# A change to a kernel

A Trainium2 kernel in raw Bass. Each change is traced through the code before it is run; then its result is given, and at the end why.

## The inputs

From the reference program:

~~~python
D_MODEL = 1024
BATCH = 1
SEQ = 256
DEPTH = 1
ATT_HEAD_DIM = 128
ATT_HEADS = 8
ATT_WIDTH = ATT_HEADS * ATT_HEAD_DIM
MOBA_BLOCK = 256
MOBA_TOPK = 3
MOBA_QCHUNK = 64
REL_BUCKETS = 32
REL_MAX_DIST = 2048
MLSTM_HEADS = 4
MLSTM_WIDTH = D_MODEL
MLSTM_HEAD_DIM = MLSTM_WIDTH // MLSTM_HEADS
MLSTM_CHUNK = 64
QKV_BLOCK = 4
CONV_WIDTH = 4
MIX_WIDTH = ATT_WIDTH + MLSTM_WIDTH
IN_COLS = 4 * ATT_WIDTH + 2 * MLSTM_WIDTH
RMS_EPS = 1e-6
LN_EPS = 1e-5
_first_inputs = first_inputs
_narrow_inputs = first_inputs
CHUNK = 64
Q_BLOCK = 128
HEAD_DIM = 64
N_DIFF_HEADS = 4
N_SB_HEADS = 8
DIFF_WIDTH = N_DIFF_HEADS * 2 * HEAD_DIM
SB_WIDTH = N_SB_HEADS * HEAD_DIM
MIX_WIDTH_2 = DIFF_WIDTH + SB_WIDTH
IN_WIDTH = 3 * MIX_WIDTH_2
D_FF = 4 * D_MODEL
ROPE_THETA = 10000.0
NORM_EPS = 1e-6
N_MOD = 6
DEPTH_3 = 2
MEM_LEN = 256
MEM_HEADS = 4
MEM_WIDTH = MEM_HEADS * HEAD_DIM
MIX_WIDTH_3 = D_MODEL
CONV_CH = MIX_WIDTH_3 - MEM_WIDTH
CONV_WIDTH_3 = 31
SWA_Q_HEADS = 12
WINDOW = 128
def setup_inputs(seed=0):
    out = dict(first_inputs(seed))
    for name, value in second_inputs(seed + 1).items():
        if name != "x":
            out[name + "_2"] = value
    for name, value in third_inputs(seed + 2).items():
        if name != "x":
            out[name + "_3"] = value
    return out
def setup_inputs(seed=0):
    import zlib
    import numpy as np
    out = dict(_drawn_inputs(seed))
    spreads = {}
    factors = {'mix_norm_g_2': 6.391,
     'lambda_q1_2': 3.499,
     'lambda_k1_2': 3.386,
     'lambda_k2_2': 3.326,
     'diff_subln_g_2': 3.196,
     'ffn_norm_g_2': 3.861,
     'mem_norm_g_3': 2.861,
     'mem_k_norm_g_3': 4.863,
     'cv_memq_norm_g_3': 5.591,
     'sw_k_norm_g_3': 2.979,
     'sw_memq_norm_g_3': 6.935}
    for name, (base, spread) in spreads.items():
        noise = np.random.default_rng([zlib.crc32(name.encode()), seed]).standard_normal(out[name].shape)
        drawn = base * np.exp(spread * noise) if base else spread * noise
        out[name] = jnp.asarray(drawn.astype(out[name].dtype))
    for name, factor in factors.items():
        out[name] = (out[name] * factor).astype(out[name].dtype)
    return out
~~~

## The kernel

This version passes the check below. Parts that the changes do not touch are left out, as marked.

~~~python
from contextlib import ExitStack
import numpy as np
import concourse.bass as bass
from concourse import mybir
F32 = mybir.dt.float32
F32R = mybir.dt.float32r
I32 = mybir.dt.int32
ALU = mybir.AluOpType
ACT = mybir.ActivationFunctionType
AX = mybir.AxisListType.X
P = 128
S = 256
NT = S // P
D = 1024
KC = D // P
# ... lines 16 to 20 left out
CONV, CONVW = 768, 31
# ... lines 22 to 42 left out
FFN = {"ff": ffn_order(("ff1",), "ff2", FF2 // 256), "dn": ffn_order(("gate", "up"), "down", FFD // 256)}
# ... lines 44 to 46 left out
SPLIT_SLOTS = 3
# ... lines 48 to 99 left out
    at, out, n = {}, [], 0
    for k, a in parts.items():
        at[k] = (n, n + a.shape[1])
# ... lines 103 to 107 left out
        self.name, self.sem, self.val, self.base = name, sem, val, base
# ... lines 109 to 128 left out
    def sig(self, name, *key, by=1):
        self.n[name] = self.n.get(name, 0) + by
        self.seen[(name,) + key] = self.n[name]
        return Signal(name, self.sem(name), self.value(name, self.n[name]), self.n[name])
    def at(self, name, *key):
        v = self.known.seen[(name,) + key] if self.known else 1
        return self.sem(name), self.value(name, v)
# ... lines 136 to 143 left out
    def bank(self, *key):
        return self.number(*key) % 4
    def fill(self, pe, *key):
        n = self.n
        self.seen[key] = n
        self.n += 1
        if n >= 4:
            name = f"drained{n % 4}"
            pe.wait_ge(self.c.sem(name), self.c.value(name, n // 4))
        return n % 4
# ... lines 154 to 158 left out
    def full(self, *key):
        n = self.number(*key)
        name = f"filled{n % 4}"
        return self.c.sem(name), self.c.value(name, n // 4 + 1)
    def free(self, *key):
        n = self.number(*key)
        name = f"drained{n % 4}"
        self.c.n[name] = max(self.c.n.get(name, 0), n // 4 + 1)
        return Signal(name, self.c.sem(name), self.c.value(name, n // 4 + 1), n // 4 + 1)
    def emptied(self, *key):
        n = self.number(*key)
        name = f"drained{n % 4}"
        return self.c.sem(name), self.c.value(name, n // 4 + 1)
# ... lines 172 to 175 left out
    def free(self, key, signal):
        n = self.number[key]
        self.freed[n] = (signal.name, signal.base)
# ... lines 179 to 204 left out
def program(nc, A, out, const_at, known=None, upto=9):
    c = Count(known[0] if known else None)
    J = Jobs(c, known[1] if known else None)
    W = Stream(c, known[2] if known else None)
    ctx = ExitStack()
    with ctx:
        c.make = lambda name: ctx.enter_context(nc.semaphore(name))
# ... lines 212 to 217 left out
        def C(name, n=0):
            a, b = const_at[name]
            v = consts[:, a:b]
            return v.rearrange("p (a b) -> p a b", a=n) if n else v
        ident, ones = C("ident"), C("ones")
        ring = sb("ring", RING, PIECE)
        xres = sb("xres", NT, D)
        nrm = sb("nrm", NT, D)
        wide = sb("wide", D)
        vcol = sb("vcol", 4, P)
        st = sb("st", 64)
# ... lines 229 to 231 left out
        aT = sb("aT", 512)
# ... lines 233 to 245 left out
        modc = sb("modc", 32)
# ... lines 247 to 252 left out
        with ExitStack() as phase:
            def sa(name, *shape):
                return phase.enter_context(nc.sbuf_tensor(name, [P, *shape], F32))
# ... lines 256 to 261 left out
        with ExitStack() as phase:
            def sp_(name, *shape, dt=F32R):
                return phase.enter_context(nc.sbuf_tensor(name, [P, *shape], dt))
# ... lines 265 to 271 left out
        with ExitStack() as phase:
            def se(name, *shape, dt=F32):
                return phase.enter_context(nc.sbuf_tensor(name, [P, *shape], dt))
            w_hi, w_lo = se("w_hi", SPLITS, PIECE // 2, dt=F32R), se("w_lo", SPLITS, PIECE // 2, dt=F32R)
            with ExitStack() as inner:
                def sf(name, *shape, dt=F32R):
                    return inner.enter_context(nc.sbuf_tensor(name, [P, *shape], dt))
# ... lines 279 to 284 left out
            eact = se("eact", 2, 512)
# ... lines 286 to 291 stand in the diff
            v = arena[:, unit * 1024 + off:unit * 1024 + off + n]
# ... lines 293 to 304 left out
        mix2 = U(12, 8, S)
        dlogit = U(9, 6, 512)
        gm, gf = U(15, D), U(14, D)
# ... lines 308 to 355 left out
        def vec(name, i=0):
            g, r = vat[name]
            if name == "cv_dw_w_3" and i >= 96:
                g, r, i = 3, 0, i - 96
            return vcol[:, g, r + i:r + i + 1]
# ... lines 361 to 474 left out
        def _(pe):
# ... lines 476 to 489 left out
            def done(last, *key):
                s = J.filled(*key)
                last.then_inc(s.sem, 1)
                return s
            def free(keys, signal):
                for k in keys:
                    W.free(k, signal)
            def turn(stage, src, n=KC):
                for q in range(n // 2):
                    b = J.fill(pe, stage, q)
                    for j in range(2):
                        for t in range(NT):
# ... lines 502 to 521 stand in the diff
                for t in range(NT):
# ... lines 523 to 556 left out
            def sum_rows(stage, name, n, mixT, ready=lambda k: None, ks=None, first=0, last_=None):
                last_ = n - 1 if last_ is None else last_
                for k in ks or range(n):
# ... lines 560 to 571 stand in the diff
# ... lines 572 to 601 left out
            def head_rms(stage, *qs):
                for q in qs:
                    pe.wait_ge(*c.at("squares", stage, q))
                    b = J.fill(pe, stage, q)
                    done(mm(ps[b][:, :], C("half"), hsq[:, q % 2, :], start=True, stop=True), stage, q)
# ... lines 607 to 609 left out
                done(nc.tensor.transpose(ps[b][:, 0:r], vrows[g][0:r, :], ident[0:r, 0:r]), "vec", g)
# ... lines 611 to 739 left out
            pe.wait_ge(*c.at("normed", "mlstm"))
            turn("mlstm", nrm)
# ... lines 742 to 749 stand in the diff
# ... lines 750 to 817 left out
            def ffn(stage):
                def split(hp):
                    pe.wait_ge(*c.at("ff_lo", stage, hp))
                    return w_hi[:, hp % SPLITS, :], w_lo[:, hp % SPLITS, :]
                def used(hp, last, job=None):
                    s = done(last, *job) if job else c.sig("ff_used", stage, hp)
                    if not job:
                        last.then_inc(s.sem, 1)
                    W.halves[stage, hp] = (s.name, s.base)
                n = FFN[stage][-1][1] + 1
                for p, (name, g) in enumerate(FFN[stage]):
                    rows = len(W.ffn_key(stage, p)) == 2
                    if rows:
                        pe.wait_ge(*c.at("f_ready", stage, g))
# ... lines 832 to 850 stand in the diff
                            hi, lo = split(hp)
                            hi, lo = (w.rearrange("p (k n) -> p k n", k=4) for w in (hi, lo))
                            for k in range(4):
                                kk = 4 * half + k
                                if p == 0 and kk % 2 == 0:
                                    pe.wait_ge(*c.at("h_split", {"ff": "ffn2", "dn": "cvf"}[stage], kk // 2))
# ... lines 857 to 862 left out
                    if (stage, name, g) == ("ff", "ff1", 12) and upto >= 3:
                        turn_memory()
# ... lines 865 to 872 stand in the diff
            turned("mem")
# ... lines 874 to 876 left out
            for t in range(NT):
                for k in range(KC):
# ... lines 879 to 893 stand in the diff
# ... lines 894 to 902 left out
            def cm_out(i):
                b = J.fill(pe, "cmO", i)
                for h in (2 * i, 2 * i + 1):
                    pe.wait_ge(*J.emptied("cmT", h))
                    m = 64 * (h % 2)
                    for t in range(NT):
                        for k in range(NT):
# ... lines 910 to 916 stand in the diff
            pe.wait_ge(*c.at("head_normed", "memk2", 0))
# ... lines 918 to 957 left out
            s = c.sig("piece_used", "cv", 3)
# ... lines 959 to 978 stand in the diff
                b = J.fill(pe, "swr", g)
                for x in range(2 * banks):
# ... lines 981 to 985 left out
            def rms_spread(g, banks):
                pe.wait_ge(*c.at("rms_rows", g))
                for y in range(banks):
                    b = J.fill(pe, "swb", g, y)
# ... lines 990 to 996 stand in the diff
            sw_project(1, 1)
# ... lines 998 to 1061 left out
                    pair_out(i - 3)
# ... lines 1063 to 1075 stand in the diff
            b = J.fill(pe, "slots")
# ... lines 1077 to 1101 left out
                def split(hp):
                    pe.wait_ge(*c.at(W.low_name(hp), hp))
                    return w_hi[:, hp % SPLITS, :], w_lo[:, hp % SPLITS, :]
# ... lines 1105 to 1156 left out
        def _(act):
            def do(ins, s=None):
                s = s or c.sig("act_step")
                ins.then_inc(s.sem, 1)
                act.wait_ge(s.sem, s.val)
# ... lines 1162 to 1183 left out
            def pair(buf, q):
                return buf[:, 2 * q:2 * q + 2, :].rearrange("p a b -> p (a b)")
# ... lines 1186 to 1199 left out
            def head_rms(stage, raws, q0=0):
                for q, raw in enumerate(raws, q0):
                    if q >= 2:
                        act.wait_ge(*J.full(stage, q - 2))
                    do(f(hsq[:, q % 2, :], raw, ACT.Square), c.sig("squares", stage, q))
                    act.wait_ge(*J.full(stage, q))
                    if q >= 2:
                        act.wait_ge(*c.at("head_normed", stage, q - 2))
                    do(f(rsw[:, q % 2, :], ps[J.bank(stage, q)][:, :], ACT.Sqrt, scale=1.0 / H64, bias=C("eps")[:, 0:1]),
                       J.free(stage, q))
# ... lines 1210 to 1229 left out
                    exps("b1", i, T384, i % 4)
# ... lines 1231 to 1252 left out
            for i in range(MH + 2):
                if i < MH:
                    act.wait_ge(*c.at("max_ready", "m", i))
                    for t, col, nk in T384:
                        x = logit[:, i % 4, col:col + nk * P]
                        do(f(x, x, ACT.Exp, bias=mcol[:, i, 2 + t:3 + t]))
# ... lines 1259 to 1269 stand in the diff
            def split_high(upto):
                for hp in range(split_at[0], upto):
                    key = SPLIT_KEYS[hp // 2]
                    if hp % 2 == 0:
                        act.wait_ge(*W.ready(key))
                    if hp >= SPLIT_SLOTS:
                        act.wait_ge(*W.split_used(hp - SPLIT_SLOTS))
# ... lines 1277 to 1282 stand in the diff
                if q == 1:
# ... lines 1284 to 1338 left out
            def ffn(stage, high, name_in, func):
                for p, (name, g) in enumerate(FFN[stage]):
                    high(2 * p + SPLITS + 1)
                    if name == name_in:
                        if g >= 2:
                            act.wait_ge(*c.at("f_ready", stage, g - 2))
# ... lines 1345 to 1355 stand in the diff
                for t in range(NT):
# ... lines 1357 to 1367 left out
            def taps(first, end):
                for n in range(first, end):
                    if n >= DIAGS:
                        act.wait_ge(*c.at("tap_used", n - DIAGS))
# ... lines 1372 to 1378 stand in the diff
            def gate(g):
                key = ("cvp", 3 + g)
                act.wait_ge(*J.full(*key))
# ... lines 1382 to 1401 left out
            act.wait_ge(*J.full("cvar"))
# ... lines 1403 to 1405 left out
            for k in range(CC):
                act.wait_ge(*c.at("conv_normed", k))
                do(f(mix3[:, k, :], cT[:, k, :], ACT.Silu, scale=vec("cv_ln_g_3", k), bias=vec("cv_ln_b_3", k)),
# ... lines 1409 to 1414 stand in the diff
            def sw_take(key, n, *parts):
                act.wait_ge(*J.full(*key))
                x = ps[J.bank(*key)]
                if n == 4:
                    act.wait_ge(*J.full("swr", 0))
                do(f(swsq[n % 4], x[:, :], ACT.Square), c.sig("sw_squares", n))
                for i, (dst, lo, cols, gain) in enumerate(parts):
                    do(f(dst, x[:, lo:lo + cols], ACT.Copy, scale=vec(gain)), J.free(*key) if i == len(parts) - 1 else None)
# ... lines 1423 to 1428 stand in the diff
                    sw_root(0)
# ... lines 1430 to 1434 left out
            for i in range(SW_PAIRS + SM_PAIRS + 2):
# ... lines 1436 to 1453 left out
                if i >= 2:
                    if i >= 4:
                        act.wait_ge(*J.full("aO", i - 4))
                    for h in (2 * i - 4, 2 * i - 3):
                        n = 384 if i - 2 < SW_PAIRS else 512
# ... lines 1459 to 1464 stand in the diff
            act.wait_ge(*c.at("rounds_ready"))
# ... lines 1466 to 1495 left out
        def _(dve):
            v = nc.vector
            def do(ins, s=None):
                s = s or c.sig("vec_step")
                ins.then_inc(s.sem, 1)
                dve.wait_ge(s.sem, s.val)
# ... lines 1502 to 1505 left out
            def bank(*key):
                dve.wait_ge(*J.full(*key))
                return ps[J.bank(*key)]
            def pair(buf, q):
                return buf[:, 2 * q:2 * q + 2, :].rearrange("p a b -> p (a b)")
            def flat(x):
                return x.rearrange("p a b -> p (a b)")
            def norm(stage, src, dst=nrm, before=lambda t: None):
                s0 = 4 * NORMS.index(stage)
                for t in range(NT):
                    before(t)
                    do(v.tensor_tensor_reduce(junk[:, :], src[:, t, :], src[:, t, :], 1.0, 0.0, ALU.mult, ALU.add,
                                              st[:, s0 + t:s0 + t + 1]), c.sig("squares_v", stage, t))
                for t in range(NT):
# ... lines 1520 to 1527 stand in the diff
                        do(v.tensor_scalar(dst[:, k0 + k, :], b[:, j * S:(j + 1) * S], gain(k), shift(k) if shift else None,
                                           ALU.mult, ALU.add if shift else ALU.bypass), J.free(stage, q) if j else None)
# ... lines 1530 to 1534 left out
                    do(v.tensor_scalar(x, b[:, 0:n], scale, None, ALU.mult), J.free(stage + "S", i))
                else:
                    do(v.scalar_tensor_tensor(x, b[:, 0:n], scale, bias, ALU.mult, ALU.add), J.free(stage + "S", i))
# ... lines 1538 to 1552 left out
            def head_normed(stage, raws, gain, q0=0):
                for q, raw in enumerate(raws, q0):
                    dve.wait_ge(*J.emptied(stage, q))
                    do(v.reciprocal(rsw[:, q % 2, :], rsw[:, q % 2, :]))
# ... lines 1557 to 1582 stand in the diff
                    for hp in range(at_[0], min(upto, 2 * len(FFN[stage]))):
# ... lines 1584 to 1586 left out
                        v.tensor_tensor(w_lo[:, hp % SPLITS, :], ring[:, W.place(key), lo:lo + PIECE // 2],
                                        w_hi[:, hp % SPLITS, :].bitcast(F32), ALU.subtract).then_inc(s.sem, 1)
# ... lines 1589 to 1631 left out
            do(v.tensor_copy(vcol[:, 0, 0:vload[0][0]], bank("vec", 0)[:, 0:vload[0][0]]), J.free("vec", 0))
# ... lines 1633 to 1733 left out
            for q in range(4):
                b = bank("mlstm", q)
                for j in range(2):
                    k = 2 * q + j
                    x = junk[:, j * S:(j + 1) * S]
                    do(v.tensor_scalar(x, xcT[:, k, :], vec("skip", k), None, ALU.mult))
# ... lines 1740 to 1752 stand in the diff
# ... lines 1753 to 1818 left out
            do(v.tensor_reduce(st[:, 44:52], junk[:, :].rearrange("p (a b) -> p a b", b=P), AX, ALU.add), c.sig("squares_v", "subln"))
# ... lines 1820 to 1822 left out
                do(v.tensor_tensor(x, x, spread(st[:, 52 + 4 * t:56 + 4 * t], P), ALU.mult), c.sig("normed", "subln") if t else None)
            for i in range(1, NSB // 2 + 2):
# ... lines 1825 to 1838 left out
                if i >= 2:
                    a = sbw[(i - 2) % 3][:, :, 384:768]
                    dve.wait_ge(*c.at("exp_done", "sb", i - 2))
# ... lines 1842 to 1848 stand in the diff
                if name == "ff1":
# ... lines 1850 to 1853 left out
                    if g == 8 and upto >= 3:
                        dve.wait_ge(c.sem("mem_in"), 16)
# ... lines 1856 to 1869 stand in the diff
                dve.wait_ge(*J.emptied("cvp", 3 + g))
# ... lines 1871 to 1932 left out
            for k in range(CC):
                v.tensor_tensor(cT[:, k, :], cT[:, k, :], lnw[:, 0, :], ALU.subtract).then_inc(c.sig("centred", k).sem, 1)
            dve.wait_ge(*J.emptied("cvar"))
            do(v.reciprocal(lnw[:, 1, :], lnw[:, 1, :]))
            for k in range(CC):
# ... lines 1938 to 1944 stand in the diff
                if name == "up":
                    x, b = ffa["dn"][:, g % 2, :], bank("up", g)
# ... lines 1947 to 1956 stand in the diff
                do(v.reciprocal(rms8[0:8, g, :], rms8[0:8, g, :]), c.sig("rms_rows", g))
# ... lines 1958 to 1967 left out
            for i in range(SW_PAIRS + SM_PAIRS + 3):
# ... lines 1969 to 1989 left out
                if 1 <= i <= SW_PAIRS + SM_PAIRS:
# ... lines 1991 to 1995 left out
                    for j in range(2):
                        for t, col, nk in T384 if p < SW_PAIRS else T512:
                            x = slog[:, (2 * p + j) % 6, col:col + nk * P]
# ... lines 1999 to 2008 stand in the diff
# ... lines 2009 to 2101 left out
            do(v.tensor_copy(mcol[:, 0, 0:1], ones[:, 0:1]), c.sig("x_ready", 5))
        @block.gpsimd
        def _(pool):
            g = nc.gpsimd
            def do(ins, s=None):
                s = s or c.sig("pool_step")
                ins.then_inc(s.sem, 1)
                pool.wait_ge(s.sem, s.val)
            def rstd(stage, src, dst, n, width, eps=RMS_EPS):
                do(g.tensor_scalar(dst, src, 1.0 / width, eps, ALU.mult, ALU.add))
                do(g.tensor_tensor(dst, dst, half_c[:, 0:n], ALU.pow), c.sig("rstd", *stage))
            def norm(stage):
                s0 = 4 * NORMS.index(stage)
                for t in range(NT):
                    pool.wait_ge(*c.at("squares_v", stage, t))
                    rstd((stage, t), st[:, s0 + t:s0 + t + 1], st[:, s0 + 2 + t:s0 + 3 + t], 1, D)
            pool.wait_ge(*c.at("exponent"))
            norm("pre")
            pool.wait_ge(*J.full("vm", 1, 1))
            for dst, col in ((gm, 2 * D), (gf, 5 * D)):
                pool.dma_start(dst, everywhere(A["ada_b_2"][:, col:col + D], D)).then_inc(c.sem("gates_bias_in"), 16)
            pool.wait_ge(*c.at("moments"))
# ... lines 2124 to 2156 stand in the diff
            n_rounds = pool.value_load(ridi[0:1, 15:16], min_val=NEXP, max_val=NROUND)
# ... lines 2158 to 2168 left out
X_READY = {"dn": 3, "so": 4}
NORMS = ["pre", "post1", "mix2", "ffn2", "mem", "final2", "cv", "cvf", "sw", "moe"]
# ... lines 2171 to 2178 left out
def build(core, inputs, upto=9):
    table, const_at = constants()
    known = None
    for _ in range(2):
# ... lines 2183 to 2186 left out
        for name, a in arrays.items():
            A[name] = nc.dram_tensor(f"in_{name}", a.shape, F32, kind="ExternalInput").ap()
# ... lines 2189 to 2197 left out
~~~

## The check

Each version is built for the chip and then run in the instruction-level simulator with its race detector on. The run must end, and the outputs must be finite and agree with the reference within bounds. A version can fail by a data race, a semaphore race, a deadlock, NaN or inf, wrong values, a read of memory that it has not written, or a refusal by the build. The simulator fills memory that was never written with NaN and refuses most reads of bytes that still belong to an earlier tile.

## Change 1, to the kernel above

~~~diff
--- before.py
+++ after.py
@@ -286,6 +286,7 @@
             hg_hi, hg_lo = se("hg_hi", KC, P, dt=F32R), se("hg_lo", KC, P, dt=F32R)
         ps = [ctx.enter_context(nc.psum_tensor(f"bank{i}", [P, 512], F32)) for i in range(4)]
         acc = [ctx.enter_context(nc.psum_tensor(f"sum{i}", [P, 512], F32)) for i in range(4)]
+        turner = [aT[:, t * P:(t + 1) * P] for t in range(NT)]
         relrow = nc.dram_tensor("relrow", (P, HEADS1, 511), F32, kind="Internal").ap()
         def U(unit, *dims, off=0):
             n = int(np.prod(dims))
@@ -502,20 +503,31 @@
                             last = nc.tensor.transpose(ps[b][:, j * S + t * P:j * S + (t + 1) * P],
                                                        src[:, t, (2 * q + j) * P:(2 * q + j + 1) * P], ident)
                     done(last, stage, q)
+            def turn_x(stage):
+                banks = [J.fill(pe, stage, q) for q in range(KC // 2)]
+                for t in range(NT):
+                    pe.wait_ge(*c.at("normed", stage, t))
+                    for k in range(KC):
+                        last = mm(ps[banks[k // 2]][:, k % 2 * S + t * P:k % 2 * S + (t + 1) * P], xres[:, t, k * P:(k + 1) * P], turner[t],
+                                  start=True, stop=True)
+                        if t == NT - 1 and k % 2:
+                            done(last, stage, k // 2)
             def turned(stage, n=4):
                 for q in range(n):
                     pe.wait_ge(*J.emptied(stage, q))
-            def proj_T(stage, w, c0, q, hT=hT):
+            def proj_T(stage, w, c0, q, hT=hT, fresh=None):
                 b = J.fill(pe, stage, q)
                 for j in range(2):
                     for k in range(KC):
+                        if fresh and j == 0 and k % 2 == 0:
+                            pe.wait_ge(*J.emptied(fresh, k // 2))
                         last = mm(ps[b][:, j * S:(j + 1) * S], w[k][:, c0 + j * P:c0 + (j + 1) * P], hT[:, k, :],
                                   start=(k == 0), stop=(k == KC - 1))
                 return done(last, stage, q)
-            def cols_T(stage, name, col, cols=512):
+            def cols_T(stage, name, col, cols=512, fresh=None):
                 w, keys = chunks(name, col, cols)
                 for q in range(cols // 256):
-                    s = proj_T(stage, w, q * 256, col // 256 + q)
+                    s = proj_T(stage, w, q * 256, col // 256 + q, fresh=None if q else fresh)
                 free(keys, s)
             def cols_tok(stage, name, col):
                 w, keys = chunks(name, col)
@@ -560,12 +572,12 @@
                     w = landed((name, k)).rearrange("p (k n) -> p k n", k=2)
                     ready(k)
                     for t in range(NT):
-                        for j in range(2):
-                            for h in range(2):
+                        for h in range(2):
+                            for j in range(2):
                                 last = mm(acc[2 * t + h][:, :], mixT[:, 2 * k + j, t * P:(t + 1) * P],
                                           w[:, j, h * 512:(h + 1) * 512], start=(k == first and j == 0), stop=(k == last_ and j == 1))
-                        if k == last_ and t == 0:
-                            last.then_inc(c.sig("sums0", stage).sem, 1)
+                            if k == last_ and t + h < 2:
+                                last.then_inc(c.sig("sums", stage, 2 * t + h).sem, 1)
                     s = c.sig("piece_used", stage, k)
                     last.then_inc(s.sem, 1)
                     free([(name, k)], s)
@@ -742,8 +754,7 @@
             b1_out(4, 5, 6, 7)
             if upto < 2:
                 return
-            pe.wait_ge(*c.at("normed", "mix2"))
-            turn("mix2", nrm)
+            turn_x("mix2")
             for x, col in enumerate((0, 512)):
                 split_cols("dqk", "w_in2", col, ((2 * x,), (2 * x + 1,)), False)
             for q in range(4):
@@ -832,19 +843,30 @@
                     else:
                         b = J.fill(pe, name, g)
                     if rows:
-                        for y in range(2 * NT):
-                            half, t = (y % 2, y // 2) if g == n - 1 else (y // 2, y % 2)
+                        if g == n - 1:
+                            for x in range(2 * NT):
+                                t, h = x // 2, x % 2
+                                for half in range(2):
+                                    hi, lo = split(2 * p + half)
+                                    tok = slice(half * S + t * P, half * S + (t + 1) * P)
+                                    for y, (a, w) in enumerate(((f_hi, hi), (f_hi, lo), (f_lo, hi))):
+                                        last = mm(acc[x][:, :], a[:, g % 4, tok], w[:, h * 512:(h + 1) * 512],
+                                                  start=False, stop=(half == 1 and y == 2))
+                                    if x == 3:
+                                        used(2 * p + half, last)
+                                if x < 3:
+                                    last.then_inc(c.sig("sums", stage, x).sem, 1)
+                            continue
+                        for half in range(2):
                             hp = 2 * p + half
                             hi, lo = split(hp)
-                            tok = slice(half * S + t * P, half * S + (t + 1) * P)
-                            for x, (a, w) in enumerate(((f_hi, hi), (f_hi, lo), (f_lo, hi))):
-                                for h in range(2):
-                                    last = mm(acc[2 * t + h][:, :], a[:, g % 4, tok], w[:, h * 512:(h + 1) * 512],
-                                              start=(g + half + x == 0), stop=(g == n - 1 and half == 1 and x == 2))
-                            if t == 1:
-                                used(hp, last)
-                            elif half == 1 and g == n - 1:
-                                last.then_inc(c.sig("sums0", stage).sem, 1)
+                            for t in range(NT):
+                                tok = slice(half * S + t * P, half * S + (t + 1) * P)
+                                for x, (a, w) in enumerate(((f_hi, hi), (f_hi, lo), (f_lo, hi))):
+                                    for h in range(2):
+                                        last = mm(acc[2 * t + h][:, :], a[:, g % 4, tok], w[:, h * 512:(h + 1) * 512],
+                                                  start=(g + half + x == 0), stop=False)
+                            used(hp, last)
                     else:
                         for half in range(2):
                             hp = 2 * p + half
@@ -865,8 +887,7 @@
             def turn_memory():
                 pe.wait_ge(*c.at("normed", "mem"))
                 turn("mem", nrm)
-            pe.wait_ge(*c.at("normed", "ffn2"))
-            turn("ffn2", nrm)
+            turn_x("ffn2")
             ffn("ff")
             if upto < 3:
                 return
@@ -879,15 +900,13 @@
                     last = mm(ps[b][:, t * 256:(t + 1) * 256], memT[:, k, t * P:(t + 1) * P], w[k][:, 256:512],
                               start=(k == 0), stop=(k == KC - 1))
             free(keys, done(last, "memv"))
-            head_rms("memk2", 0)
             def mem_attend(stage, qsrc):
                 attend(stage, MEMH, T512,
                        lambda h, t, dst, nk: mm(dst, qsrc[64 * (h % 2):64 * (h % 2) + 64, h // 2, t * P:(t + 1) * P],
                                                 memkT[64 * (h % 2):64 * (h % 2) + 64, h // 2, :], start=True, stop=True),
                        lambda h: lambda k: memv[:, k, h * 64:(h + 1) * 64], lambda h: (64 * (h % 2), 64))
-            pe.wait_ge(*c.at("normed", "cv"))
-            turn("cv", nrm)
-            turned("cv")
+            turn_x("cv")
+            head_rms("memk2", 0)
             def cm_scores(h):
                 b, m = J.fill(pe, "cmS", h), 64 * (h % 2)
                 for t in range(NT):
@@ -910,7 +929,7 @@
                             last = mm(ps[b][m:m + 64, t * P:(t + 1) * P], memv[:, k, h * 64:(h + 1) * 64],
                                       probT[:, h % 2, (2 * t + k) * P:(2 * t + k + 1) * P], start=(k == 0), stop=(k == 1))
                 done(last, "cmO", i)
-            cols_T("cvp", "cv_in", 2 * CONV, 256)
+            cols_T("cvp", "cv_in", 2 * CONV, 256, fresh="cv")
             cols_T("cvp", "cv_in", CONV, 256)
             head_rms("cvq2", 1)
             cols_T("cvp", "cv_in", 0, 256)
@@ -959,20 +978,17 @@
             last.then_inc(s.sem, 1)
             free([("cv_out", 3)], s)
             sum_rows("cv", "cv_out", 4, mix3, lambda k: pe.wait_ge(*c.at("conv_act", 2 * k + 1)), (0, 1, 2), 3, 2)
-            pe.wait_ge(*c.at("normed", "cvf"))
-            turn("cvf", nrm)
+            turn_x("cvf")
             ffn("dn")
             if upto < 4:
                 return
-            pe.wait_ge(*c.at("normed", "sw"))
-            turn("sw", nrm)
-            turned("sw")
-            def sw_project(g, q):
+            turn_x("sw")
+            def sw_project(g, q, fresh=None):
                 w = []
                 for h in range(2):
                     v = landed(("sw_in", g, h)).rearrange("p (k n) -> p k n", k=4)
                     w += [v[:, k, :] for k in range(4)]
-                s = proj_T("swp", w, q * 256, 2 * g + q)
+                s = proj_T("swp", w, q * 256, 2 * g + q, fresh=fresh)
                 if q:
                     free([("sw_in", g, h) for h in range(2)], s)
             def rms_rows(g, banks):
@@ -990,7 +1006,7 @@
                     for j in range(2):
                         last = mm(ps[b][:, j * S:(j + 1) * S], C("rows8", 4)[0:8, 2 * y + j, :], rms8[0:8, g, :], start=True, stop=True)
                     done(last, "swb", g, y)
-            sw_project(0, 0)
+            sw_project(0, 0, fresh="sw")
             sw_project(0, 1)
             sw_project(1, 0)
             rms_rows(0, 2)
@@ -1063,13 +1079,13 @@
             sw_out(3)
             if upto < 5:
                 return
-            pe.wait_ge(*c.at("normed", "moe"))
-            turn("moe", nrm)
-            turned("moe")
+            turn_x("moe")
             pe.wait_ge(c.sem("rw_in"), 16)
             b = J.fill(pe, "router")
             for t in range(NT):
                 for k in range(KC):
+                    if t == 0 and k % 2 == 0:
+                        pe.wait_ge(*J.emptied("moe", k // 2))
                     last = mm(ps[b][:, t * 8:t * 8 + 8], hT[:, k, t * P:(t + 1) * P], rw[:, k, :], start=(k == 0), stop=(k == KC - 1))
             done(last, "router")
             pe.wait_ge(*c.at("selected"))
@@ -1259,11 +1275,33 @@
                     do(f(mcol[:, i, 6:8], mcol[:, i, 4:6], ACT.Exp, scale=-1.0), c.sig("exp_done", "m", i))
                 if 1 <= i <= MH:
                     probs_T("m", i - 1, T384, "mO")
-            for t in range(NT):
-                act.wait_ge(*(c.at("piece_used", "b1", 7) if t else c.at("sums0", "b1")))
-                for h in range(2):
-                    do(f(logit[:, 2 * t + h, :], acc[2 * t + h][:, :], ACT.Square, accum_out=st[:, 4 + 2 * t + h:5 + 2 * t + h]),
-                       c.sig("squares", "post1", t) if h else None)
+            def root(stage, t):
+                s0 = 4 * NORMS.index(stage)
+                act.wait_ge(*c.at("squares_v", stage, t))
+                do(f(st[:, s0 + 2 + t:s0 + 3 + t], st[:, s0 + t:s0 + t + 1], ACT.Sqrt, scale=1.0 / D, bias=C("eps")[:, 0:1]), c.sig("root", stage, t))
+            def gains(stage, gain):
+                for q in (1, 3):
+                    act.wait_ge(*J.full(stage, q))
+                    for j in range(2):
+                        k = 2 * q + j
+                        do(f(hT[:, k, :], ps[J.bank(stage, q)][:, j * S:(j + 1) * S], ACT.Copy, scale=gain(k)), J.free(stage, q) if j else None)
+            def high_gains(stage, gain, shift=None, hi=hT_hi):
+                for q in range(KC // 2):
+                    act.wait_ge(*J.full(stage, q))
+                    for j in range(2):
+                        k = 2 * q + j
+                        s = c.sig("h_high", stage, q) if j else None
+                        if shift:
+                            do(f(hi[:, k, :], ps[J.bank(stage, q)][:, j * S:(j + 1) * S], ACT.Identity, scale=gain(k), bias=shift(k)), s)
+                        else:
+                            do(f(hi[:, k, :], ps[J.bank(stage, q)][:, j * S:(j + 1) * S], ACT.Copy, scale=gain(k)), s)
+            for x in range(2 * NT):
+                act.wait_ge(*(c.at("piece_used", "b1", 7) if x == 3 else c.at("sums", "b1", x)))
+                do(f(logit[:, x, :], acc[x][:, :], ACT.Square, accum_out=st[:, 4 + x:5 + x]), c.sig("squares", "post1", x // 2) if x % 2 else None)
+                if x % 2:
+                    t = x // 2
+                    act.wait_ge(*c.at("post1_sum", t))
+                    do(f(st[:, 40 + t:41 + t], st[:, 4 + 2 * t:5 + 2 * t], ACT.Sqrt, scale=1.0 / D, bias=C("eps")[:, 0:1]), c.sig("root", "post1", t))
             if upto < 2:
                 return
             split_at = [0]
@@ -1277,6 +1315,10 @@
                     lo = (hp % 2) * (PIECE // 2)
                     go(f(d_hi[:, hp % SPLIT_SLOTS, :], ring[:, W.place(key), lo:lo + PIECE // 2], ACT.Copy), c.sig("d_hi", hp))
                 split_at[0] = upto
+            split_high(SPLIT_SLOTS)
+            for t in range(NT):
+                root("mix2", t)
+            high_gains("mix2", lambda k: modc[:, 8 + k:9 + k], lambda k: modc[:, k:k + 1], dT_hi)
             split_high(7)
             for q in range(4):
                 copy(qraw[:, q, :], ("dqk", q))
@@ -1345,11 +1387,18 @@
                         copy(ffa[stage][:, g % 2, :], (name, g), func=func)
             high = high_parts("ff")
             high(SPLITS)
+            for t in range(NT):
+                root("ffn2", t)
+            high_gains("ffn2", lambda k: modc[:, 24 + k:25 + k], lambda k: modc[:, 16 + k:17 + k])
             ffn("ff", high, "ff1", ACT.Relu)
             if upto < 3:
                 return
+            for stage in ("final2", "cv"):
+                for t in range(NT):
+                    root(stage, t)
             copy(pair(memkT, 0), ("memk", 0))
             copy(memv[:, :, :].rearrange("p a b -> p (a b)"), ("memv",))
+            gains("cv", lambda k: vec("cv_attn_norm_g_3", k))
             head_rms("memk2", [pair(memkT, 0)])
             def cm_exps(h):
                 act.wait_ge(*c.at("cm_max", h))
@@ -1372,7 +1421,6 @@
                     k, d = CONV_TAPS[n]
                     col = vec("cv_dw_w_3", CC * (CONVW - 1 - d) + k)
                     go(f(diag[:, n % DIAGS, :], ident, ACT.Copy, scale=col), c.sig("tap_ready", n))
-            act.wait_ge(*c.at("normed", "cv"))
             taps(0, DIAGS)
             copy(pair(mqT, 0), ("cvp", 6))
             head_rms("cvq2", [pair(mqT, 0)], 1)
@@ -1409,6 +1457,9 @@
                    c.sig("conv_act", k))
             high = high_parts("dn")
             high(SPLITS)
+            for t in range(NT):
+                root("cvf", t)
+            high_gains("cvf", lambda k: vec("cv_ffn_norm_g_3", k))
             ffn("dn", high, "gate", ACT.Silu)
             if upto < 4:
                 return
@@ -1423,6 +1474,9 @@
             def sw_root(g):
                 act.wait_ge(*J.full("swr", g))
                 do(f(rms8[0:8, g, :], ps[J.bank("swr", g)][0:8, 0:S], ACT.Sqrt, scale=1.0 / H64, bias=C("eps")[0:8, 0:1]), J.free("swr", g))
+            for t in range(NT):
+                root("sw", t)
+            gains("sw", lambda k: vec("sw_attn_norm_g_3", k))
             for g in range(2):
                 sw_take(("swp", 2 * g), 2 * g, (flat(swq[:, 3 * g:3 * g + 2, :]), 0, 512, "sw_q_norm_g_3"))
                 if g:
@@ -1459,6 +1513,9 @@
                         copy(logit[:, h % 4, 0:n], ("aT", h), n)
             if upto < 5:
                 return
+            for t in range(NT):
+                root("moe", t)
+            gains("moe", lambda k: vec("sw_ffn_norm_g_3", k))
             act.wait_ge(*c.at("router_max"))
             for t in range(NT):
                 do(f(rt[:, 2, t, :], rt[:, 0, t, :], ACT.Exp, bias=xtr[:, t, 0:1]), c.sig("exp_done", "router") if t else None)
@@ -1520,8 +1577,8 @@
                     dve.wait_ge(*c.at("rstd", stage, t))
                     do(v.tensor_scalar(dst[:, t, :], src[:, t, :], st[:, s0 + 2 + t:s0 + 3 + t], None, ALU.mult),
                        c.sig("normed", stage) if t else None)
-            def gains(stage, gain, shift=None, n=KC, dst=hT, k0=0):
-                for q in range(n // 2):
+            def gains(stage, gain, shift=None, n=KC, dst=hT, k0=0, every=1):
+                for q in range(0, n // 2, every):
                     b = bank(stage, q)
                     for j in range(2):
                         k = 2 * q + j
@@ -1557,26 +1614,52 @@
                     do(v.scalar_tensor_tensor(raw, raw, gain[q - q0], rsw[:, q % 2, :], ALU.mult, ALU.mult),
                        c.sig("head_normed", stage, q))
             def add_sums(stage, last, gate=None):
-                def add(t):
-                    dve.wait_ge(*(c.at(*last) if t else c.at("sums0", stage)))
+                def add(t, h):
+                    dve.wait_ge(*(c.at(*last) if t + h == 2 else c.at("sums", stage, 2 * t + h)))
+                    x, a = xres[:, t, h * 512:(h + 1) * 512], acc[2 * t + h][:, :]
+                    if gate is not None:
+                        do(v.tensor_tensor(junk[:, 0:512], a, gate[:, h * 512:(h + 1) * 512], ALU.mult))
+                        a = junk[:, 0:512]
+                    do(v.tensor_tensor(x, x, a, ALU.add))
+                return add
+            def invert(stage, t):
+                s0 = 4 * NORMS.index(stage)
+                dve.wait_ge(*c.at("root", stage, t))
+                do(v.reciprocal(st[:, s0 + 2 + t:s0 + 3 + t], st[:, s0 + 2 + t:s0 + 3 + t]))
+                return st[:, s0 + 2 + t:s0 + 3 + t]
+            def squares_x(stage, make):
+                s0 = 4 * NORMS.index(stage)
+                for t in range(NT):
+                    part = st[:, s0 + 2 + t:s0 + 3 + t]
                     for h in range(2):
-                        x, a = xres[:, t, h * 512:(h + 1) * 512], acc[2 * t + h][:, :]
-                        if gate is not None:
-                            do(v.tensor_tensor(junk[:, 0:512], a, gate[:, h * 512:(h + 1) * 512], ALU.mult))
-                            a = junk[:, 0:512]
-                        do(v.tensor_tensor(x, x, a, ALU.add), c.sig("x_ready", X_READY[stage]) if stage in X_READY and t + h == 2 else None)
-                return add
+                        make(t, h)
+                        x = xres[:, t, h * 512:(h + 1) * 512]
+                        do(v.tensor_tensor_reduce(junk[:, 512:1024], x, x, 1.0, part if h else 0.0, ALU.mult, ALU.add,
+                                                  st[:, s0 + t:s0 + t + 1] if h else part), c.sig("squares_v", stage, t) if h else None)
+            def norm_x(stage, make):
+                squares_x(stage, make)
+                for t in range(NT):
+                    r = invert(stage, t)
+                    do(v.tensor_scalar(turner[t], ident, r, None, ALU.mult), c.sig("normed", stage, t))
+            def split_gains(stage, gain, shift=None, hi=hT_hi, lo=hT_lo):
+                for q in range(KC // 2):
+                    b, x = bank(stage, q), junk[:, (q % 2) * 512:(q % 2) * 512 + 512]
+                    if shift:
+                        for j in range(2):
+                            k = 2 * q + j
+                            do(v.tensor_scalar(x[:, j * S:(j + 1) * S], b[:, j * S:(j + 1) * S], gain(k), shift(k), ALU.mult, ALU.add),
+                               J.free(stage, q) if j else None)
+                        dve.wait_ge(*c.at("h_high", stage, q))
+                        do(v.tensor_tensor(pair(lo, q), x, pair(hi, q).bitcast(F32), ALU.subtract), c.sig("h_split", stage, q))
+                    else:
+                        dve.wait_ge(*c.at("h_high", stage, q))
+                        for j in range(2):
+                            k = 2 * q + j
+                            do(v.scalar_tensor_tensor(lo[:, k, :], b[:, j * S:(j + 1) * S], gain(k), hi[:, k, :].bitcast(F32), ALU.mult, ALU.subtract),
+                               c.sig("h_split", stage, q) if j else None)
             def split(hi, lo, x, s):
                 do(v.tensor_copy(hi, x))
                 do(v.tensor_tensor(lo, x, hi.bitcast(F32), ALU.subtract), s)
-            def split_gains(stage, gain, shift=None, hi=hT_hi, lo=hT_lo):
-                for q in range(KC // 2):
-                    b, x = bank(stage, q), junk[:, (q % 2) * 512:(q % 2) * 512 + 512]
-                    for j in range(2):
-                        k = 2 * q + j
-                        do(v.tensor_scalar(x[:, j * S:(j + 1) * S], b[:, j * S:(j + 1) * S], gain(k), shift(k) if shift else None,
-                                           ALU.mult, ALU.add if shift else ALU.bypass), J.free(stage, q) if j else None)
-                    split(pair(hi, q), pair(lo, q), x, c.sig("h_split", stage, q))
             def low_parts(stage):
                 at_ = [0]
                 def low(upto):
@@ -1740,13 +1823,17 @@
                     do(v.scalar_tensor_tensor(x, b[:, j * S:(j + 1) * S], vec("mh_norm", k), x, ALU.mult, ALU.add))
                     do(v.tensor_tensor(mix1[:, 8 + k, :], mix1[:, 8 + k, :], x, ALU.mult), J.free("mlstm", q) if j else None)
             dve.wait_ge(c.sem("wide_in"), 16)
-            def post1(t):
-                dve.wait_ge(*c.at("rstd", "post1", t))
-                for h in range(2):
-                    cs = slice(h * 512, (h + 1) * 512)
-                    do(v.scalar_tensor_tensor(nrm[:, t, cs], acc[2 * t + h][:, :], st[:, 40 + t:41 + t], wide[:, cs], ALU.mult, ALU.mult))
-                    do(v.tensor_tensor(xres[:, t, cs], xres[:, t, cs], nrm[:, t, cs], ALU.add), c.sig("x_ready", 1) if t + h == 2 else None)
-            norm("mix2", xres, before=post1)
+            for t in range(NT):
+                dve.wait_ge(*c.at("squares", "post1", t))
+                do(v.tensor_tensor(st[:, 4 + 2 * t:5 + 2 * t], st[:, 4 + 2 * t:5 + 2 * t], st[:, 5 + 2 * t:6 + 2 * t], ALU.add), c.sig("post1_sum", t))
+            def post1(t, h):
+                if h == 0:
+                    dve.wait_ge(*c.at("root", "post1", t))
+                    do(v.reciprocal(st[:, 40 + t:41 + t], st[:, 40 + t:41 + t]))
+                cs = slice(h * 512, (h + 1) * 512)
+                do(v.scalar_tensor_tensor(nrm[:, t, cs], acc[2 * t + h][:, :], st[:, 40 + t:41 + t], wide[:, cs], ALU.mult, ALU.mult))
+                do(v.tensor_tensor(xres[:, t, cs], xres[:, t, cs], nrm[:, t, cs], ALU.add), c.sig("x_ready", 1) if t + h == 2 else None)
+            norm_x("mix2", post1)
             if upto < 2:
                 return
             dve.wait_ge(c.sem("small_in"), 80)
@@ -1842,7 +1929,7 @@
                     do(v.tensor_tensor(a, a, earlier, ALU.mult), c.sig("sticks_ready", i - 2))
             low = low_parts("ff")
             low(SPLITS)
-            norm("ffn2", xres, before=add_sums("b2", ("piece_used", "b2", 3), gm))
+            norm_x("ffn2", add_sums("b2", ("piece_used", "b2", 3), gm))
             split_gains("ffn2", lambda k: modc[:, 24 + k:25 + k], lambda k: modc[:, 16 + k:17 + k])
             for p, (name, g) in enumerate(FFN["ff"]):
                 low(2 * p + SPLITS + 1)
@@ -1856,14 +1943,17 @@
                         norm("mem", memx)
                     if g == 12 and upto >= 3:
                         gains("mem", lambda k: vec("mem_norm_g_3", k), dst=memT)
-            norm("final2", xres, before=add_sums("ff", ("ff_used", "ff", 2 * len(FFN["ff"]) - 1), gf))
+            squares_x("final2", add_sums("ff", ("ff_used", "ff", 2 * len(FFN["ff"]) - 1), gf))
             dve.wait_ge(c.sem("final_gain_in"), 16)
-            def final2(t):
-                do(v.tensor_tensor(xres[:, t, :], nrm[:, t, :], wide[:, :], ALU.mult), c.sig("x_ready", 2) if t else None)
-            norm("cv", xres, before=final2)
+            def final2(t, h):
+                if h == 0:
+                    invert("final2", t)
+                x, r = xres[:, t, h * 512:(h + 1) * 512], st[:, 4 * NORMS.index("final2") + 2 + t:4 * NORMS.index("final2") + 3 + t]
+                do(v.scalar_tensor_tensor(x, x, r, wide[:, h * 512:(h + 1) * 512], ALU.mult, ALU.mult))
+            norm_x("cv", final2)
             if upto < 3:
                 return
-            gains("cv", lambda k: vec("cv_attn_norm_g_3", k))
+            gains("cv", lambda k: vec("cv_attn_norm_g_3", k), every=2)
             head_normed("memk2", [pair(memkT, 0)], [vec("mem_k_norm_g_3")])
             def glu(g):
                 b = bank("cvp", g)
@@ -1938,7 +2028,7 @@
                 v.tensor_tensor(cT[:, k, :], cT[:, k, :], lnw[:, 1, :], ALU.mult).then_inc(c.sig("conv_normed", k).sem, 1)
             low = low_parts("dn")
             low(SPLITS)
-            norm("cvf", xres, before=add_sums("cv", ("piece_used", "cv", 2)))
+            norm_x("cvf", add_sums("cv", ("piece_used", "cv", 2)))
             split_gains("cvf", lambda k: vec("cv_ffn_norm_g_3", k))
             for p, (name, g) in enumerate(FFN["dn"]):
                 low(2 * p + SPLITS + 1)
@@ -1947,10 +2037,10 @@
                     dve.wait_ge(*J.emptied("gate", g))
                     do(v.tensor_tensor(x, x, b[:, :], ALU.mult), J.free("up", g))
                     f_split("dn", g)
-            norm("sw", xres, before=add_sums("dn", ("ff_used", "dn", 2 * len(FFN["dn"]) - 1)))
+            norm_x("sw", add_sums("dn", ("ff_used", "dn", 2 * len(FFN["dn"]) - 1)))
             if upto < 4:
                 return
-            gains("sw", lambda k: vec("sw_attn_norm_g_3", k))
+            gains("sw", lambda k: vec("sw_attn_norm_g_3", k), every=2)
             do(v.tensor_scalar(fsink[:, :], sinkb[:, :], -1.0, None, ALU.mult))
             def rms_invert(g):
                 dve.wait_ge(*J.emptied("swr", g))
@@ -1999,10 +2089,12 @@
                             do(v.tensor_scalar(x, x, m[:, 12 + 2 * j + t:13 + 2 * j + t], None, ALU.mult), c.sig("pair_probs", p) if t + j == 2 else None)
                 if i >= 3:
                     do(v.tensor_copy(mix3[:, i - 3, :], bank("aO", i - 3)[:, 0:S]), J.free("aO", i - 3))
-            norm("moe", xres, before=add_sums("so", ("piece_used", "so", 3)))
+            norm_x("moe", add_sums("so", ("piece_used", "so", 3)))
             if upto < 5:
                 return
-            gains("moe", lambda k: vec("sw_ffn_norm_g_3", k))
+            gains("moe", lambda k: vec("sw_ffn_norm_g_3", k), every=2)
+            for t in range(NT):
+                do(v.tensor_scalar(nrm[:, t, :], xres[:, t, :], st[:, 4 * NORMS.index("moe") + 2 + t:4 * NORMS.index("moe") + 3 + t], None, ALU.mult))
             do(v.tensor_copy(flat(rt[:, 0, :, :]), bank("router")[:, 0:16]), J.free("router"))
             for t in range(NT):
                 l = rt[:, 0, t, :]
@@ -2124,33 +2216,23 @@
             var = cmp[:, 1, 1:1 + 4 * MH:2]
             do(g.tensor_scalar(var, var, LN_EPS, None, ALU.add))
             do(g.tensor_tensor(var, var, half_c[:, 0:2 * MH], ALU.pow), c.sig("rstd", "mlstm"))
-            for t in range(NT):
-                pool.wait_ge(*c.at("squares", "post1", t))
-                do(g.tensor_tensor(st[:, 4 + 2 * t:5 + 2 * t], st[:, 4 + 2 * t:5 + 2 * t], st[:, 5 + 2 * t:6 + 2 * t], ALU.add))
-                rstd(("post1", t), st[:, 4 + 2 * t:5 + 2 * t], st[:, 40 + t:41 + t], 1, D)
-            norm("mix2")
             if upto < 2:
                 return
             pool.wait_ge(*c.at("x_ready", 1))
             pool.dma_start(wide[:, :], everywhere(A["final_norm_g_2"], D)).then_inc(c.sem("final_gain_in"), 16)
             pool.wait_ge(*c.at("squares_v", "subln"))
             rstd(("subln",), st[:, 44:52], st[:, 52:60], 8, P)
-            norm("ffn2")
             if upto >= 3:
                 pool.dma_start(memx, A["mem_3"].rearrange("a (t p) d -> p (a t) d", p=P)).then_inc(c.sem("mem_in"), 16)
                 norm("mem")
-            norm("final2")
-            norm("cv")
             if upto < 3:
                 return
-            norm("cvf")
-            norm("sw")
             if upto < 4:
                 return
+            pool.wait_ge(*c.at("normed", "sw", 1))
             for h in range(SWAH):
                 do(g.tensor_scalar(swbias[h], C("reach"), -(2.0 ** (-8.0 * (h + 1) / SWAH)) * H64 ** 0.5, 0.0, ALU.mult, ALU.add),
                    c.sig("sw_bias") if h == SWAH - 1 else None)
-            norm("moe")
             if upto < 5:
                 return
             pool.wait_ge(*c.at("rounds_ready"))
~~~

### Trace

1. Hunks in order, facts only.
- `turner`: two 128-column views of `aT`, one per token tile.
- PE `turn_x`: claims four `ps` banks and multiplies `xres` by `turner`. `proj_T`, `cols_T` and `sw_project` gain `fresh`.
- `sum_rows` and the last row group of `ffn`: `sums0` becomes `sums` with index 0..2; h and j swap.
- Call sites mix2, ffn2, cv, cvf, sw, moe use `turn_x`; the `turned` waits for cv, sw and moe go; `head_rms("memk2", 0)` moves after `turn_x("cv")`.
- ACT: `root`, `gains` (q 1 and 3), `high_gains`, and a post1 loop over four acc banks.
- DVE: `invert`, `squares_x`, `norm_x`, a new `split_gains`, `every=2`, `post1` and `final2` per half, `nrm` for moe.
- Pool: the norms from post1 on, other than `mem`, go; a wait on `normed`, sw, 1 is added.

2. `turn_x` arithmetic. The output is [128 columns of x, 128 tokens] = sum over partition p of xres[p, m] * turner[p, n]. With turner = ident * r[p] this is xres[n, m] * r[n], the normalised transpose. For k=0, t=0 the target is columns 0..127 of banks[0]; for k=1, t=1 it is 384..511; for k=7, t=1 it is the same end of banks[3]. Each matmul has start and stop set. The Trainium skill says a starting matmul clears bits of the whole bank but not data, so finished neighbours survive. `done` fires on t=1 and odd k, four times, for q=0..3. Matmuls complete in order by the same skill, so `filled` covers both tiles.

3. `sums`. In `sum_rows` the condition `t + h < 2` holds for (0,0), (0,1), (1,0), giving indices 0, 1, 2; the fourth bank is covered by `piece_used`. `add` uses `last` exactly when `t + h == 2`. In the last `ffn` group, x=0, 1, 2 signal `sums` on the half=1, y=2 matmul, and x=3 releases both halves with `used`. Its start flag is False, and earlier groups opened the sums at `g + half + x == 0`. Each acc bank is a separate tensor, so draining acc[0] while acc[3] fills involves two different banks. The counts agree.

4. post1: can ACT and DVE lock each other? ACT at x=1 signals `squares`, post1, 0, then waits for `post1_sum` 0. DVE's first loop needs only that signal and produces the sum. ACT writes root 0 in st[40] and goes on to x=2, 3; DVE's t=1 sum needs only those. `post1` then reads acc[0], acc[1] after root 0. No cycle.

5. `squares_x` columns. For mix2 s0=8: parts in st[10], st[11], totals in st[8], st[9]. h=0 writes the part, h=1 takes it as its start value, and `do` waits between them. ACT's root then overwrites the part column after `squares_v`. For moe s0=36, up to st[39], below post1's st[40]. No overlap. Whether an AP start value is accepted by the reduce is not printed.

6. `turner` and `xres` reuse. DVE rewrites both for ffn2 only after `sums`, b2, 0, which PE raises long after mix2's matmuls. The later stages repeat this with their own `sums`. The other uses of `aT` are left out, so its state at mix2 cannot be decided from the printed lines.

7. cv, sw and moe shares. DVE takes q 0, 2 and ACT takes q 1, 3; each ends in `J.free(stage, q)`, once per bank. `proj_T` waits `J.emptied(fresh, k // 2)` at k=0, 2, 4, 6 before reading hT, and the router does so on t=0. All four banks are counted.

8. `split_gains` with shift (mix2, ffn2). DVE frees bank q after its own two reads: `J.free(stage, q) if j else None`. ACT's `high_gains` reads the same bank on its own. Can PE overwrite before ACT has read? In `ffn` the first job lands in the bank of q=0, and for p=0 each even kk waits `h_split` kk // 2; DVE raises that only after `h_high` q, that is after ACT's read. Later banks come after all four waits. That overwrite closes for ffn2; the dqk waits are left out. Both engines do read one bank after `J.full` with nothing between them. The Trainium skill says ScalarE and VectorE reads of one bank and quadrant at once collide on the chip; whether the detector reports two reads is not printed. This stays possible.

9. `split_gains` without shift. The only such call is `split_gains("cvf", lambda k: vec("cv_ffn_norm_g_3", k))`. Its branch waits `h_high`, then issues two `scalar_tensor_tensor` whose signal is `c.sig("h_split", stage, q) if j else None`. No `J.free` is there. Does ACT free the bank instead? `high_gains` passes `s = c.sig("h_high", stage, q) if j else None` in both branches; no `J.free` either. The removed version had `J.free(stage, q) if j else None` on this path. So four cvf jobs, one per bank, never raise `drained0`..`drained3`.

10. The consequence. Let cvf q=0 be job n, with earlier jobs of the bank freed. `fill` for job n+4 waits `drained{n % 4}` for `(n + 4) // 4` = n//4 + 1. The semaphore counts one increment per freed job; jobs before n in that bank give n//4. With n=40, bank 0: jobs 0, 4, ..., 36 give 10 and the wait is for 11. The missing one is job 40's own free. `free` computes its value from the number, but `do` adds only 1.

11. Who fills next? After `turn_x("cvf")` PE runs `ffn("dn")`, whose first entry, a gate or up product, reaches `b = J.fill(pe, name, g)`. Its job is n+4. Any later increment of that bank comes from a job PE has not yet issued, so PE stops. ACT then waits in `high` for PE to use the first half, and DVE in `low` for ACT's high part. This does not depend on timing.

12. Remaining places. ACT's roots for final2 and cv come before its memk and memv copies; DVE's cv squares need no PE, so that order closes. `x_ready` for 2, 3 and 4 is no longer raised; their waiters are left out. Pool's new wait on `normed`, sw, 1 has its producer in `norm_x("sw")`, after the stop.

13. Weighing. The missing release of cvf's four banks is certain on every schedule and stops PE at the first product of the `dn` feed-forward. The shared bank reads of step 8 come earlier but are only possible as a reported conflict. The forecast is a hang.

Verdict before the run: it deadlocks (chance of passing: 4 in 100).

### Result

The version failed with a data race.

~~~text
PsumBankConflict: PSUM bank conflict (core 0): Activation READ(bank3) and the earlier DVE READ(bank3) both use PSUM bank 3, partitions 0-31, and nothing orders them: the earlier instruction is DVE instruction #364 and engine Activation is only synchronized with DVE instructions through #356.
Prior Instruction I-10208 : DVE TensorScalarPtr wait:S[filled3]>=29 out=[dt.float32@junk_set:[[1024, 128], [1, 256]]] in=[dt.float32@bank3_set:[[512, 128], [1, 256]], dt.float32@modc_set+8:[[32, 128], [1, 1]], dt.float32@modc_set:[[32, 128], [1, 1]]] op0=AluOpType.mult reverse0=False op1=AluOpType.add reverse1=False apply_transpose=False is_tensor_scalar_addr=False is_scalar_tensor_tensor=False is_tensor_tensor_scan=False negate_second_output=False  update:S[vec_step]++1
Current Instruction I-7705 : ACT Activation wait:S[filled3]>=29 out=[dt.float32r@dT_hi_set:[[2048, 128], [1, 256]]] in=[dt.float32@bank3_set:[[512, 128], [1, 256]], dt.float32@modc_set:[[32, 128], [1, 1]], dt.float32@modc_set+8:[[32, 128], [1, 1]], 0] func=ActivationFunctionType.Identity  update:S[act_step]++1
~~~

## Trying a fix

Step 8 found this: DVE #364 into `junk` and the Activation read into `dT_hi` both wait only for `filled3` >= 29, at mix2 q=0, k=0. The DVE wait for `h_high` must precede its reads. Step 9's missing cvf free is mended in the same loop.

~~~diff
--- before.py
+++ after.py
@@ -1645,17 +1645,10 @@
                 for q in range(KC // 2):
                     b, x = bank(stage, q), junk[:, (q % 2) * 512:(q % 2) * 512 + 512]
-                    if shift:
-                        for j in range(2):
-                            k = 2 * q + j
-                            do(v.tensor_scalar(x[:, j * S:(j + 1) * S], b[:, j * S:(j + 1) * S], gain(k), shift(k), ALU.mult, ALU.add),
-                               J.free(stage, q) if j else None)
-                        dve.wait_ge(*c.at("h_high", stage, q))
-                        do(v.tensor_tensor(pair(lo, q), x, pair(hi, q).bitcast(F32), ALU.subtract), c.sig("h_split", stage, q))
-                    else:
-                        dve.wait_ge(*c.at("h_high", stage, q))
-                        for j in range(2):
-                            k = 2 * q + j
-                            do(v.scalar_tensor_tensor(lo[:, k, :], b[:, j * S:(j + 1) * S], gain(k), hi[:, k, :].bitcast(F32), ALU.mult, ALU.subtract),
-                               c.sig("h_split", stage, q) if j else None)
+                    dve.wait_ge(*c.at("h_high", stage, q))
+                    for j in range(2):
+                        k = 2 * q + j
+                        do(v.tensor_scalar(x[:, j * S:(j + 1) * S], b[:, j * S:(j + 1) * S], gain(k), shift(k) if shift else None,
+                                           ALU.mult, ALU.add if shift else ALU.bypass), J.free(stage, q) if j else None)
+                    do(v.tensor_tensor(pair(lo, q), x, pair(hi, q).bitcast(F32), ALU.subtract), c.sig("h_split", stage, q))
             def split(hi, lo, x, s):
                 do(v.tensor_copy(hi, x))
~~~

ACT's second read raises `h_high` before DVE touches the bank, and DVE's free follows both engines' reads. ACT's reads need only `J.full`, so no cycle arises. Every cvf bank is freed once. The remaining risk is a fault hidden behind this one: Pool's `memx` load no longer waits for ffn2's squares, and if its place is shared with the b2 stage it may race. The left-out uses of `aT` are a smaller risk. Chance of passing: 62 in 100.

The patched version failed with a data race.

~~~text
RaceCondition: Single-core race (core 0)
WRITE(arena) without proper synchronization with prior op WRITE(arena) that updates mem_in to 16, but this WRITE only waited on mem_in >= 0. The prior op is SDMA packets on SWDGE queue 0 (qPoolDynamic) engines 0,1,2,3,4,5,6,7,8,9,10,11,12,13,14,15 (#3 on engine 0).
Prior Instruction I-12645 :  PL DMACopy wait:S[rstd]>=4 out=[dt.float32@arena_set+12288:[[16384, 128], [1024, 2], [1, 1024]]] in=[dt.float32@in_mem_3_set:[[1024, 128], [131072, 2], [1, 1024]]] queue=qPoolDynamic mode=Copy oob_is_err=True cce_op=AluOpType.bypass single_packet=False ant_dge_precooked=False  update:S[mem_in]+=16
[cut]
~~~

### A second try, on top of the first

The bank conflict at mix2 is gone; a fault that it hid now shows. Pool's DMA of `mem_3` writes two rows of 1024 from `arena` offset 12288, units 12 and 13. `mix2 = U(12, 8, S)` is the same 2048 columns. The DMA waits only for `rstd` >= 4, raised by the subln job, while the b2 stage still has to fill and read `mix2`. The later write is cut from the message; it is likely one into `mix2`. The change removed `norm("ffn2")` from Pool, whose waits on `squares_v` stood before the load. DVE raises `squares_v`, ffn2, 1 only after `piece_used`, b2, 3, so that wait restores the order behind the last read of `mix2`. The `swbias` writes already have such a wait, on `normed`, sw, 1.

~~~diff
--- before.py
+++ after.py
@@ -2217,4 +2217,5 @@
             rstd(("subln",), st[:, 44:52], st[:, 52:60], 8, P)
             if upto >= 3:
+                pool.wait_ge(*c.at("squares_v", "ffn2", 1))
                 pool.dma_start(memx, A["mem_3"].rearrange("a (t p) d -> p (a t) d", p=P)).then_inc(c.sem("mem_in"), 16)
                 norm("mem")
~~~

The load now starts after the b2 sums have read all of `mix2`, as it did before the change. DVE raises ffn2's squares without needing memory, and asks for `mem_in` only at g == 8 of the feed-forward, so the wait closes no cycle. No count changes. Later stages have not yet run, so another fault may still be hidden, above all in the uses of `aT` or in an order that the removed Pool norms gave. Chance of passing: 72 in 100.

The patched version passed the check.

The last run confirms both mends in the simulator; the patched version was not run on a chip. The patch cures the faults, but gives up DVE's overlap with ACT on a bank and cvf's fused branch. No run tested the cvf free alone. "must precede its reads" is too strong: ACT could wait for DVE instead. That b2 fills and reads `mix2` is a guess at left-out lines, and the later write of the second message is cut, so its part in that race is inferred from the matching columns and from the run that passed.

## Why change 1 failed

Unordered reads by two engines of one bank and quadrant conflict: the first message applies that rule, and the Trainium skill's PSUM page agrees. Before the change DVE alone read these banks in `split_gains`, so no second reader needed an order.

The fault is real on the chip too: that page measures ScalarE-read with VectorE-read on one bank and quadrant raising `PSUM_COLLISION`, mostly with wrong data, when the accesses overlap.

The second fault follows another rule: a load into reused memory has to be ordered after the accesses of the earlier use. Pool's `norm("ffn2")` had most likely given that order by its waits on `squares_v`, although its visible work was arithmetic.

The trace in hindsight. Step 8 found the pair, "Both engines do read one bank after `J.full` with nothing between them", cited the skill's warning, then left it open because "whether the detector reports two reads is not printed". The PSUM page includes reads against reads. Step 13 then called it "only possible" and ranked it below the hang. The order is missing on every schedule, already at mix2, well before cvf.

The fault in steps 9 to 11 stands in the printed code, but its hang was never run, since the conflict stopped the version first. The patched version frees cvf's four banks.

The race on `arena` was missed. Step 1 notes that Pool's norms go, and step 12 looks at ACT's roots, `x_ready` and the new wait on `normed`; neither asks which waits before the load of `mem_3` went with `norm("ffn2")`.

To carry over. When a change lets ScalarE and VectorE both read one PSUM bank in the same quadrant, look for a chain of waits that puts one reader after the other; a shared wait on the producer does not order the two, and the PSUM page counts reads against reads as collisions. When it removes work from an engine, ask which later instruction on that engine, a DMA included, relied on the waits that go with it.
